# A change to a kernel

A Trainium2 kernel in raw Bass. Each change is traced through the code before it is run; then its result is given, and at the end why.

## The inputs

From the reference program:

~~~python
D_MODEL = 1024
BATCH = 1
SEQ = 256
DEPTH = 2
N_A_LAYERS = DEPTH // 2
N_B_LAYERS = DEPTH - N_A_LAYERS
LRU_WIDTH = 1280
LRU_BLOCK = 256
LRU_HEADS = LRU_WIDTH // LRU_BLOCK
CONV_WIDTH = 4
LRU_C = 8.0
N_HEADS = 8
N_KV_HEADS = 4
HEAD_DIM = 128
KV_GROUP = N_HEADS // N_KV_HEADS
MOBA_BLOCK = 256
MOBA_TOPK = 3
Q_CHUNK = 16
REL_BUCKETS = 32
REL_MAX_DIST = 128
D_FF = -(-8 * D_MODEL // (3 * 256)) * 256
RMS_EPS = 1e-6
NEG_INF = -1e30
PLE_DIM = 256
D_MIX = D_MODEL
MLA_HEADS = 8
MLA_NOPE = 64
MLA_ROPE = 32
MLA_V = 64
Q_LORA = 256
KV_LORA = 128
DIL_HEADS = 8
DIL_HEAD_DIM = 64
DIL_CONFIGS = ((128, 1), (512, 4), (2048, 16))
D_FF_2 = 2816
MACARON = 0.5
ROPE_THETA = 10000.0
EPS = 1e-6
Q_BLOCK = 128
NEG = -1e30
N_NORMS = 8
MLA_WIDTH = MLA_HEADS * MLA_V
DIL_WIDTH = DIL_HEADS * DIL_HEAD_DIM
N_IN = Q_LORA + KV_LORA + MLA_ROPE + 3 * DIL_WIDTH
_drawn_inputs = setup_inputs
def setup_inputs(seed=0):
    out = dict(first_inputs(seed))
    for name, value in second_inputs(seed + 1).items():
        if name != "x":
            out[name + "_2"] = value
    return out
def setup_inputs(seed=0):
    import zlib
    import numpy as np
    out = dict(_drawn_inputs(seed))
    spreads = {}
    factors = {'norm_mix': 8.0,
     'norm_ffn': 6.23,
     'lru_b_gates': 8.0,
     'kv_mod_b': 3.214,
     'kv_norm': 8.0,
     'rel_bias': 3.537,
     'q_norm_2': 8.0,
     'kv_norm_2': 4.403,
     'group_out_norm_2': 3.312}
    for name, (base, spread) in spreads.items():
        noise = np.random.default_rng([zlib.crc32(name.encode()), seed]).standard_normal(out[name].shape)
        drawn = base * np.exp(spread * noise) if base else spread * noise
        out[name] = __import__('jax').numpy.asarray(drawn.astype(out[name].dtype))
    for name, factor in factors.items():
        out[name] = (out[name] * factor).astype(out[name].dtype)
    return out
~~~

## The kernel

This version passes the check below. Parts that the changes do not touch are left out, as marked.

~~~python
import math
from contextlib import ExitStack
import numpy as np
import concourse.bass as bass
from concourse import mybir
F32 = mybir.dt.float32
F32R = mybir.dt.float32r
I32 = mybir.dt.int32
ALU = mybir.AluOpType
ACT = mybir.ActivationFunctionType
P = 128
S = 256
D = 1024
CH = D // P
# ... lines 15 to 17 left out
LCH = LRU // P
LHEADS = 5
HEADS = 8
# ... lines 21 to 47 left out
RING = 3
MOD_GROUPS = 7
MOD_RING = 2
G_MIX0, G_A0, G_B0, G_KV, G_MIX1, G_A1, G_B1 = range(MOD_GROUPS)
N_MIX0, N_FFN0, N_KV, N_FFN1, N_FIN = range(5)
L_PRE1, L_POST1, L_PREMIX, L_QLAT, L_KVLAT, L_GMLA, L_GDIL, L_POSTMIX, L_PRE2, L_POST2, L_PREPLE, L_POSTPLE = range(12)
# ... lines 54 to 56 left out
APPLY_CHUNKS = [CH] * 5 + [8, 8, 2, 1, 4, 4, 8, 8] * LAYERS2
def before(counts, n):
    return sum(counts[:n])
def norm2(l, k):
    return 5 + 12 * l + k
def apply2(l, k):
    return 5 + 8 * l + k
def norm_at(n):
    return {L_KVLAT: 2, L_GDIL: 4}.get((n - 5) % 12, 0) if n >= 5 else 0
def base2(l, k=0):
    return B_L2 + l * PER_L2 + k
# ... lines 68 to 74 stand in the diff
    COL_AT[_name] = _n
    _n += _k
NCOLS = _n
def build(nc, stream, mods, x_t, cols_d, onehot, rb_t, masks, pos, p_t, out_t):
    scratch = nc.dram_tensor("bias_rows", (HEADS, P, 512), F32, kind="Internal").ap()
    with ExitStack() as ctx:
        def sb(name, shape, dt=F32):
            return ctx.enter_context(nc.sbuf_tensor(name, shape, dt))
        def sem(name):
            return ctx.enter_context(nc.semaphore(name))
        bank = [ctx.enter_context(nc.psum_tensor(f"bank{i}", [P, 512], F32)) for i in range(8)]
# ... lines 86 to 106 left out
        shared = sb("shared", [P, 4 * 2048])
        mod_raw = shared[:, 0:4096].rearrange("p (r n) -> p r n", r=2)
        mod_acc = shared[:, 4096:8192].rearrange("p (r n) -> p r n", r=2)
        f = shared[:, 0:2048].rearrange("p (c s) -> p c s", c=CH)
# ... lines 111 to 121 stand in the diff
            v = work[:, at:at + n]
            if len(shape) == 2:
                v = v.rearrange("p (a b) -> p a b", a=shape[0])
            elif len(shape) == 3:
                v = v.rearrange("p (a b c) -> p a b c", a=shape[0], b=shape[1])
            return v
        y_br = area(0, LCH, S)
        xc = area(2560, LCH, S)
        r_g = area(5120, LCH, S)
        i_g = area(7680, LCH, S)
        rbb = area(5120, HEADS, P)
        bias_rows = area(6144, HEADS, 512)
        onehot_sb = area(10240, 512)
        gate_s = area(0, 2, 512)
        hid = area(1024, 2, 512)
        q_a = area(0, CH, S)
# ... lines 138 to 160 stand in the diff
        xp = sb("xp", [P, 2, 2, S + 3])
        rb_sb = sb("rb_sb", [32, HEADS])
        def col(name, k):
            return cols[:, COL_AT[name] + k:COL_AT[name] + k + 1]
        def modcol(g, k):
            return modc[:, 16 * g + k:16 * g + k + 1]
        s_cols, s_x, s_rb, s_oh = sem("cols_landed"), sem("x_landed"), sem("rb_landed"), sem("onehot_landed")
        landed = [sem(f"slab_landed{r}") for r in range(RING)]
        mod_landed = [sem(f"mod_landed{r}") for r in range(MOD_RING)]
        s_late = sem("late_landed")
        s_rows = sem("bias_rows_stored")
        s_bias = sem("bias_landed")
        s_out = sem("out_stored")
        hi_ready, lo_ready, slab_done = sem("hi_ready"), sem("lo_ready"), sem("slab_done")
        bank_done = sem("bank_done")
        sq_ready, stat_ready, var_ready, rs0_ready = sem("sq_ready"), sem("stat_ready"), sem("var_ready"), sem("rs0_ready")
        newton, rstd_ready = sem("newton"), sem("rstd_ready")
        nt_ready, nh_ready, nl_ready = sem("normed_ready"), sem("normed_hi_ready"), sem("normed_lo_ready")
        x_ready, f_ready, f_scaled = sem("x_ready"), sem("f_ready"), sem("f_scaled")
        silu_done, hid_done, hh_ready, hl_ready = sem("silu_done"), sem("hid_done"), sem("hid_hi_ready"), sem("hid_lo_ready")
        const_ready = sem("const_ready")
        ident0 = sem("ident_zeroed")
        rbb_ready = sem("rbb_ready")
        row_mm, row_ev = sem("bias_row_made"), sem("bias_row_copied")
        cs_ready = sem("cs_ready")
        mod_step, mod_red, modc_ready = sem("mod_step"), sem("mod_reduced"), sem("modc_ready")
        acc_zero = sem("acc_zero")
        scale_ready = sem("scale_ready")
        half_ready = sem("half_ready")
        lam_act, lam_dve = sem("lambda_act"), sem("lambda_dve")
        pad_zero = sem("pad_zero")
        xbr_ready, conv_step, conv_done, y_ready = sem("xbr_copied"), sem("conv_step"), sem("conv_done"), sem("gelu_ready")
        xch_ready, xcl_ready = sem("conv_hi_ready"), sem("conv_lo_ready")
        gate_done, gates_ready = sem("gates_made"), sem("gates_ready")
        bi_ready, decay_ready = sem("gated_input_ready"), sem("decay_ready")
        mult2_step, mult2_ready, mult_ready = sem("mult2_step"), sem("mult2_ready"), sem("mult_ready")
        scan_step, z_ready, zh_ready, zl_ready = sem("scan_step"), sem("z_ready"), sem("z_hi_ready"), sem("z_lo_ready")
# ... lines 198 to 203 stand in the diff
        pg_ready = sem("ple_gate_ready")
        block = ctx.enter_context(nc.Block())
        U_LRU, U_FFN0, U_MOBA, U_FFN1, U_FIN = range(5)
        def u2(l, k):
# ... lines 208 to 210 left out
        def _(sp):
# ... lines 212 to 215 left out
            with sp.Fori(1, SLABS // RING) as i:
                for r in range(RING):
                    src = stream[bass.ds(i * RING + r, 1)].rearrange("a p n -> p (a n)")
                    split = sp.snap(i * RING + (r - RING + 1))
                    sp.wait_ge(lo_ready, split)
                    sp.dma_start(raw[:, r, :], src).then_inc(landed[r], 16)
# ... lines 222 to 229 left out
        def _(pool):
# ... lines 231 to 239 left out
            with pool.Fori(1, 8 * MOD_GROUPS // MOD_RING) as i:
                for r in range(MOD_RING):
                    src = mods[bass.ds(i * MOD_RING + r, 1)].rearrange("a p n -> p (a n)")
                    used = pool.snap(i * MOD_RING + (r - MOD_RING + 1))
                    pool.wait_ge(mod_step, used)
                    pool.dma_start(mod_raw[:, r, :], src).then_inc(mod_landed[r], 16)
            pool.wait_ge(mod_red, MOD_GROUPS)
# ... lines 247 to 252 stand in the diff
                pe.matmul(out, w_h, v_h, start=start, stop=False, skip_group_check=True)
                pe.matmul(out, w_h, v_l, start=False, stop=False, skip_group_check=True)
                return pe.matmul(out, w_l, v_h, start=False, stop=stop, skip_group_check=True)
# ... lines 256 to 304 left out
            def ffn(i, b, ap):
                f0 = FJ * i
                def group(j, ready, slot, chunk_ready=None, j_par=None):
                    par = j_par
                    for k, out in enumerate((bank[par], bank[2 + par])):
# ... lines 310 to 312 left out
                        feature_slab(slot + k, out, chunk_ready if k == 0 else None).then_inc(slab_done, 1)
                def down(j, ready, slot, par, first=False, last=False):
                    pe.wait_ge(lo_ready, ready)
                    pe.wait_ge(hl_ready, j + (f0 + 1))
                    sums_slab(slot, hid_hi[:, par], hid_lo[:, par], first, last).then_inc(slab_done, 1)
# ... lines 318 to 328 left out
            def attention(heads, qk, pv, o0):
                n = len(heads)
                def score(k):
                    if k >= 2:
                        pe.wait_ge(sc_done, heads[k] - 1)
# ... lines 334 to 337 left out
                            mm = pe.matmul(out, lhs, rhs, start=(t == 0 and i == 0), stop=(i == len(parts) - 1), skip_group_check=True)
                    mm.then_inc(qk_done, 1)
                def turn(k):
# ... lines 341 to 347 stand in the diff
                def weigh(k):
                    pe.wait_ge(pt_done, heads[k] + 1)
# ... lines 350 to 356 stand in the diff
                    if 0 <= k < n:
                        turn(k)
                    if k >= 1:
# ... lines 360 to 371 left out
            for i in range(10):
                s = B_WIN + i
                need_slab(s)
                if i in (0, 1):
                    pe.wait_ge(row_ev, HEADS)
# ... lines 377 to 380 left out
                feature_slab(s, bank[i % 4], before(APPLY_CHUNKS, A_MIX0) if i == 0 else None).then_inc(slab_done, 1)
            for hd in range(LHEADS):
# ... lines 383 to 386 left out
                for k in range(2):
# ... lines 388 to 394 left out
                    mm.then_inc(slab_done if k == 1 and hd in GATE_ENDS else gate_done, 1)
# ... lines 396 to 398 left out
            for i in range(LHEADS):
                need_slab(B_LOUT + i)
                pe.wait_ge(zl_ready, i + 1)
                sums_slab(B_LOUT + i, a_hi[:, 2 * i:2 * i + 2], a_lo[:, 2 * i:2 * i + 2], i == 0, i == LHEADS - 1).then_inc(slab_done, 1)
# ... lines 403 to 407 left out
            for i in range(4):
# ... lines 409 to 415 left out
                mm.then_inc(slab_done, 1)
            for i in range(4):
                need_slab(B_Q + i)
                pe.wait_ge(qkv_act, i + 1)
                feature_slab(B_Q + i, bank[i], before(APPLY_CHUNKS, A_MIX1) if i == 0 else None).then_inc(slab_done, 1)
            pe.wait_ge(qkv_act, 8)
# ... lines 422 to 426 left out
            for i in range(4):
                need_slab(B_O + i)
                pe.wait_ge(o_done, 2 * i + 2 if i else HEADS)
                sums_slab(B_O + i, a_hi[:, 2 * i:2 * i + 2], a_lo[:, 2 * i:2 * i + 2], i == 0, i == 3).then_inc(slab_done, 1)
# ... lines 431 to 433 left out
            for l in range(LAYERS2):
# ... lines 435 to 439 left out
                d0, c0 = 8 * l, 8 + 8 * l
                for i in range(8):
                    need_slab(b + i)
                    if i in (4, 5, 6, 7):
                        pe.wait_ge(qkv_dve, d0 + i - 3)
# ... lines 445 to 448 left out
                    mm.then_inc(slab_done, 1)
# ... lines 450 to 455 left out
                pe.wait_ge(qkv_dve, d0 + 5)
                feature_slab(sC, bank[0], None, 1, P).then_inc(up_done, 1)
                at = before(APPLY_CHUNKS, apply2(l, LA_KVLAT))
                pe.wait_ge(nl_ready, at + 1)
                pe.wait_ge(qkv_dve, d0 + 6)
                lat_h, lat_l = hid_hi[:, 0, 0, :], hid_lo[:, 0, 0, :]
                for k in range(2):
                    if k == 1:
                        pe.wait_ge(qkv_act, c0 + 1)
# ... lines 465 to 468 left out
                for t in range(2):
                    wh, wl = weights(sC, 1024 + 512, 512)
                    tk = slice(t * P, (t + 1) * P)
# ... lines 472 to 474 left out
                mm.then_inc(slab_done, 1)
                need_slab(sQ)
                at = before(APPLY_CHUNKS, apply2(l, LA_QLAT))
                pe.wait_ge(nl_ready, at + 2)
                pe.wait_ge(qkv_act, c0 + 2)
                for k, out in enumerate((bank[3], bank[6], bank[7], bank[0])):
                    if k == 3:
                        pe.wait_ge(qkv_dve, d0 + 7)
# ... lines 483 to 488 left out
                mm.then_inc(slab_done, 1)
                pe.wait_ge(qkv_act, c0 + 8)
                pe.wait_ge(qkv_dve, d0 + 8)
                def qk(k, t):
# ... lines 493 to 503 stand in the diff
                    r = slice(64 * (h % 2), 64 * (h % 2) + 64)
                    gate = 8 + 8 * l + k // 2 - 1 if k >= 4 and k % 2 == 0 else None
                    return lambda kt: v[:, kt, h * 64:(h + 1) * 64], bank[4 + (k // 2) % 2][r, 0:256], gate
                attention([HEADS + 16 * l + k for k in range(16)], qk, pv, 0)
                norm_stat(norm2(l, L_GMLA), 0)
                norm_stat(norm2(l, L_GDIL), 1)
                for i in range(4):
                    need_slab(base2(l, M_OUT) + i)
                    pe.wait_ge(nl_ready, before(APPLY_CHUNKS, apply2(l, LA_GMLA)) + 2 * i + 2)
                    sums_slab(base2(l, M_OUT) + i, a_hi[:, 2 * i:2 * i + 2], a_lo[:, 2 * i:2 * i + 2], i == 0, i == 3).then_inc(slab_done, 1)
# ... lines 514 to 524 left out
                mm.then_inc(slab_done, 1)
                norm_stat(norm2(l, L_PREPLE), 1)
                for i in range(4):
# ... lines 528 to 530 left out
                    feature_slab(base2(l, M_PGATE) + i, bank[i], before(APPLY_CHUNKS, apply2(l, LA_PREPLE)) if i == 0 else None).then_inc(slab_done, 1)
                norm_stat(norm2(l, L_POSTPLE), 0)
        @block.scalar
        def _(act):
            made = [0]
            def split_to(n):
                for s in range(made[0], min(n, SLABS)):
                    act.wait_ge(landed[s % RING], 16 * (s // RING + 1))
                    if s >= RING:
                        act.wait_ge(slab_done, s - RING + 1)
                    act.copy(w_hi[:, s % RING, :], raw[:, s % RING, :]).then_inc(hi_ready, 1)
                made[0] = max(made[0], min(n, SLABS))
            def squares(n, src, ready):
                for c in range(NORM_CHUNKS[n]):
                    ready(c)
                    act.activation(sq[:, norm_at(n) + c, :], src(c), ACT.Square).then_inc(sq_ready, 1)
# ... lines 547 to 549 left out
            def normed_hi(ap, out, shift=None, free=None, at=0):
                if free is not None:
                    act.wait_ge(slab_done, free)
                for c in range(APPLY_CHUNKS[ap]):
                    act.wait_ge(nt_ready, before(APPLY_CHUNKS, ap) + c + 1)
                    if shift is None:
                        ins = act.copy(out(c), sq[:, at + c, :])
                    else:
                        ins = act.activation(out(c), sq[:, c, :], ACT.Identity, bias=shift(c))
                    ins.then_inc(nh_ready, 1)
# ... lines 560 to 619 left out
            for i in range(5):
# ... lines 621 to 626 left out
                sums = bank[i % 4]
                act.copy(xp[:, i % 2, :, 3:S + 3], sums[:, :].rearrange("p (c s) -> p c s", c=2))
                for m in range(2):
                    c = 2 * i + m
                    ins = act.activation(xc[:, c, :], sums[:, m * S:(m + 1) * S], ACT.Identity,
                                         scale=col("conv_w", 3 * LCH + c), bias=col("conv_b", c))
                ins.then_inc(xbr_ready, 1)
                split_to(s + 4)
            for i in range(5):
                s = B_WIN + 5 + i
                act.wait_ge(slab_done, s + 1)
# ... lines 638 to 640 left out
            act.wait_ge(slab_done, B_GATE)
            for hd in range(LHEADS):
                act.wait_ge(conv_done, hd + 1)
                act.copy(a_hi[:, 2 * hd:2 * hd + 2, :], xc[:, 2 * hd:2 * hd + 2, :]).then_inc(xch_ready, 1)
            act.wait_ge(s_rows, 16)
            for hd in range(LHEADS):
                for k, dst in enumerate((r_g, i_g)):
                    if k == 1 and hd in GATE_ENDS:
                        act.wait_ge(slab_done, B_GATE + hd // 2 + 1)
                    else:
                        act.wait_ge(gate_done, 2 * hd + k + 1 - sum(h < hd for h in GATE_ENDS))
                    for m in range(2):
                        c = 2 * hd + m
                        ins = act.activation(dst[:, c, :], bank[(2 * hd + k) % 4][:, m * S:(m + 1) * S], ACT.Sigmoid,
                                             bias=col("b_gates", k * LCH + c))
                    ins.then_inc(gates_ready, 1)
            act.wait_ge(lam_dve, LAM_STEPS)
            for hd in range(LHEADS):
                act.wait_ge(bi_ready, hd + 1)
                for c in (2 * hd, 2 * hd + 1):
                    act.activation(xc[:, c, :], r_g[:, c, :], ACT.Exp, scale=lam[:, 6, c:c + 1])
                    ins = act.activation(r_g[:, c, :], r_g[:, c, :], ACT.Tanh, scale=lam[:, 7, c:c + 1])
                ins.then_inc(decay_ready, 1)
# ... lines 664 to 667 left out
            for hd in range(LHEADS):
                act.wait_ge(z_ready, hd + 1)
                act.copy(a_hi[:, 2 * hd:2 * hd + 2, :], i_g[:, 2 * hd:2 * hd + 2, :]).then_inc(zh_ready, 1)
# ... lines 671 to 683 left out
            for i in range(4):
                act.wait_ge(slab_done, B_KV + i + 1)
                dst = k_a[:, 2 * i:2 * i + 2, :] if i < 2 else v_a[:, :, 256 * (i - 2):256 * (i - 1)]
                act.copy(dst, bank[i][:, :].rearrange("p (c s) -> p c s", c=2)).then_inc(qkv_act, 1)
# ... lines 688 to 690 left out
            for i in range(4):
                act.wait_ge(slab_done, B_Q + i + 1)
                act.activation(q_a[:, 2 * i:2 * i + 2, :], bank[i][:, :].rearrange("p (c s) -> p c s", c=2), ACT.Copy,
                               scale=P ** -0.5).then_inc(qkv_act, 1)
                split_to(B_Q + i + 4)
            def attention(heads, copy_out=None):
                n = len(heads)
                def exps(k):
                    h = heads[k]
# ... lines 700 to 706 stand in the diff
                    ins.then_inc(exp_done, 1)
                def turned(k):
                    h = heads[k]
# ... lines 710 to 716 stand in the diff
                    if k + 2 < n:
                        exps(k + 2)
                    if copy_out is not None and k >= 1:
                        copy_out(k - 1)
            def moba_out(h):
                act.wait_ge(pv_done, h + 1)
                act.copy(a_hi[:, h, :], bank[4 + h % 2][:, 0:256]).then_inc(oh_done, 1)
            attention(list(range(HEADS)), moba_out)
# ... lines 725 to 736 left out
            for l in range(LAYERS2):
# ... lines 738 to 740 left out
                if l == 0:
                    for k in range(4):
                        act.wait_ge(trig_step, TRIG_AT[k])
                        act.activation(rope[:, k, :], red[:, k % 2, :], ACT.Sin).then_inc(trig_act, 1)
# ... lines 745 to 748 left out
                x_norm(norm2(l, L_PREMIX), u2(l, 0))
                normed_hi(apply2(l, LA_PREMIX), a_out)
                split_to(b + 3)
                c0, d0 = 8 + 8 * l, 8 * l
# ... lines 753 to 762 stand in the diff
                rsqrt(norm2(l, L_KVLAT))
                normed_hi(apply2(l, LA_KVLAT), lambda c: hid_hi[:, 0, 0, :], at=2)
                act.wait_ge(slab_done, b + 8)
                act.copy(v_dil[:, :, 256:512], bank[3][:, :].rearrange("p (c s) -> p c s", c=2)).then_inc(qkv_act, 1)
                split_to(b + 11)
                for k in range(2):
                    act.wait_ge(up_done, UP2 * l + 2 + k)
                    act.copy(k_nope[:, 2 * k:2 * k + 2, :], bank[1 + k][:, :].rearrange("p (c s) -> p c s", c=2)).then_inc(qkv_act, 1)
                act.wait_ge(up_done, UP2 * l + 4)
                act.copy(v_mla[:, 0, :], bank[4][:, :]).then_inc(qkv_act, 1)
                act.wait_ge(slab_done, b + 9)
                act.copy(v_mla[:, 1, :], bank[5][:, :]).then_inc(qkv_act, 1)
# ... lines 775 to 782 stand in the diff
                o0 = 8 + 8 * l
                squares(norm2(l, L_GMLA), lambda c: f[:, c, :], lambda c: act.wait_ge(o_done, o0 + 8))
                squares(norm2(l, L_GDIL), lambda c: f[:, 4 + c, :], lambda c: None)
# ... lines 786 to 788 left out
                normed_hi(apply2(l, LA_GDIL), lambda c: a_hi[:, 4 + c, :], at=4)
# ... lines 790 to 796 left out
                act.wait_ge(slab_done, bf + 3 * FJ)
                act.copy(hid_hi[:, 1], ptok[:, l]).then_inc(ph_ready, 1)
# ... lines 799 to 803 left out
                for i in range(4):
                    act.wait_ge(slab_done, base2(l, M_PGATE) + i + 1)
# ... lines 806 to 811 left out
        def _(dve):
# ... lines 813 to 815 left out
            def split_to(n):
                for s in range(made[0], min(n, SLABS)):
                    dve.wait_ge(hi_ready, s + 1)
                    dve.tensor_tensor(w_lo[:, s % RING, :], raw[:, s % RING, :], w_hi[:, s % RING, :].bitcast(F32),
                                      ALU.subtract).then_inc(lo_ready, 1)
                made[0] = max(made[0], min(n, SLABS))
            def mod(g, kc):
# ... lines 823 to 825 left out
                if kc == 0:
                    if g >= 2:
                        dve.wait_ge(mod_red, g - 1)
                    ins = dve.tensor_scalar(acc, mod_raw[:, s % MOD_RING, :], cs[:, 0:1], None, ALU.mult)
                else:
                    dve.wait_ge(mod_step, s)
                    ins = dve.scalar_tensor_tensor(out=acc, in0=mod_raw[:, s % MOD_RING, :], scalar=cs[:, kc:kc + 1], in1=acc,
                                                   op0=ALU.mult, op1=ALU.add)
                ins.then_inc(mod_step, 1)
                steps[0] += 1
            def mod_columns(g, b):
                dve.wait_ge(mod_red, g + 1)
                at = COL_AT["mod_b"] + 16 * g
                dve.tensor_tensor(modc[:, 16 * g:16 * g + 16], bank[b][:, 0:16], cols[:, at:at + 16], ALU.add).then_inc(modc_ready, 1)
            def scale_of(k, g, at, gain):
                dve.wait_ge(modc_ready, g + 1)
                dve.scalar_tensor_tensor(out=scale1[:, CH * k:CH * k + CH], in0=modc[:, 16 * g + at:16 * g + at + CH], scalar=1.0,
                                         in1=cols[:, gain:gain + CH], op0=ALU.add, op1=ALU.mult).then_inc(scale_ready, 1)
            def root(n, b, features):
                dve.wait_ge(stat_ready, n + 1)
                dve.tensor_scalar(var[:, :], bank[b][:, 0:S], 1.0 / features, EPS, ALU.mult, ALU.add).then_inc(var_ready, 1)
                dve.wait_ge(rs0_ready, n + 1)
                dve.scalar_tensor_tensor(out=nwt[:, :], in0=rs0[:, :], scalar=-0.5, in1=rs0[:, :], op0=ALU.mult, op1=ALU.mult).then_inc(newton, 1)
# ... lines 849 to 853 left out
            def normed(ap, n, src, gain, hi, lo, shift=None, at=0):
                a0, m = before(APPLY_CHUNKS, ap), APPLY_CHUNKS[ap]
                def low(c):
                    dve.wait_ge(nh_ready, a0 + c + 1)
                    if shift is None:
                        ins = dve.tensor_tensor(lo(c), sq[:, at + c, :], hi(c).bitcast(F32), ALU.subtract)
                    else:
                        ins = dve.scalar_tensor_tensor(out=lo(c), in0=sq[:, at + c, :], scalar=shift(c), in1=hi(c).bitcast(F32),
# ... lines 862 to 961 left out
            at = COL_AT["lambda"]
# ... lines 963 to 967 left out
            for l in range(LAYERS2):
                for k in range(2):
                    at = COL_AT["gains2"] + 64 * l + CH * (1 + 4 * k)
# ... lines 971 to 977 left out
            for i in range(5):
                s = B_WIN + i
                dve.wait_ge(xbr_ready, i + 1)
                for k in range(3):
                    for m in range(2):
# ... lines 983 to 985 left out
                        ins = dve.scalar_tensor_tensor(out=xc[:, c, :], in0=xp[:, i % 2, m, k:k + S], scalar=col("conv_w", k * LCH + c),
# ... lines 987 to 994 left out
            for hd in range(LHEADS):
                dve.wait_ge(xch_ready, hd + 1)
                dve.tensor_tensor(a_lo[:, 2 * hd:2 * hd + 2, :], xc[:, 2 * hd:2 * hd + 2, :], a_hi[:, 2 * hd:2 * hd + 2, :].bitcast(F32),
                                  ALU.subtract).then_inc(xcl_ready, 1)
            for hd in range(LHEADS):
                h2 = slice(2 * hd, 2 * hd + 2)
                dve.wait_ge(gates_ready, 2 * hd + 2)
                dve.tensor_tensor(i_g[:, h2, :], i_g[:, h2, :], xc[:, h2, :], ALU.mult).then_inc(bi_ready, 1)
# ... lines 1003 to 1007 left out
            for hd in range(LHEADS):
                h2, tmp = slice(2 * hd, 2 * hd + 2), sq[:, 2 * (hd % 4):2 * (hd % 4) + 2, :]
                dve.wait_ge(decay_ready, hd + 1)
                dve.tensor_tensor(tmp, xc[:, h2, :], xc[:, h2, :], ALU.mult).then_inc(mult2_step, 1)
                dve.wait_ge(mult2_step, hd + 1)
                dve.scalar_tensor_tensor(out=r_g[:, h2, :], in0=tmp, scalar=1.0, in1=r_g[:, h2, :], op0=ALU.add, op1=ALU.mult).then_inc(mult2_ready, 1)
            def z_low(hd):
                h2 = slice(2 * hd, 2 * hd + 2)
                dve.wait_ge(zh_ready, hd + 1)
                dve.tensor_tensor(a_lo[:, h2, :], i_g[:, h2, :], a_hi[:, h2, :].bitcast(F32), ALU.subtract).then_inc(zl_ready, 1)
            for hd in range(LHEADS):
                h2 = slice(2 * hd, 2 * hd + 2)
                dve.wait_ge(mult_ready, hd + 1)
                dve.tensor_tensor(i_g[:, h2, :], i_g[:, h2, :], r_g[:, h2, :], ALU.mult).then_inc(scan_step, 1)
                dve.wait_ge(scan_step, 2 * hd + 1)
                for c in (2 * hd, 2 * hd + 1):
                    ins = dve.tensor_tensor_scan(r_g[:, c, :], xc[:, c, :], i_g[:, c, :], 0.0, ALU.mult, ALU.add)
                ins.then_inc(scan_step, 1)
                dve.wait_ge(scan_step, 2 * hd + 2)
                dve.tensor_tensor(i_g[:, h2, :], r_g[:, h2, :], y_br[:, h2, :], ALU.mult).then_inc(z_ready, 1)
# ... lines 1028 to 1055 left out
            def attention(heads, add, copy_out):
                n = len(heads)
                def scores(k):
                    h = heads[k]
# ... lines 1060 to 1073 stand in the diff
                    for t, (lo, hi) in enumerate(((0, P), (P, 384))):
                        ins = dve.tensor_scalar(pr[:, h % 2, lo:hi], pr[:, h % 2, lo:hi], rsum[:, h % 2, t:t + 1], None, ALU.mult)
                    ins.then_inc(pn_done, 1)
                for k in range(-3, n + 1):
# ... lines 1078 to 1083 left out
            def moba_out(h):
                dve.wait_ge(oh_done, h + 1)
                dve.tensor_tensor(a_lo[:, h, :], bank[4 + h % 2][:, 0:256], a_hi[:, h, :].bitcast(F32), ALU.subtract).then_inc(o_done, 1)
# ... lines 1087 to 1105 left out
            for c in range(CH):
                dve.scalar_tensor_tensor(out=x[:, c, :], in0=x[:, c, :], scalar=col("final_norm", c), in1=rstd[:, N_FIN % 2, :],
                                         op0=ALU.mult, op1=ALU.mult).then_inc(x_ready, 1)
# ... lines 1109 to 1112 left out
            def post(l, k, n, b, gain):
                root(n, b, D)
                p = 4 * l + k
                def add(c):
                    dve.wait_ge(f_scaled, CH * p + c + 1)
                    dve.tensor_tensor(x[:, c, :], x[:, c, :], f[:, c, :], ALU.add).then_inc(x_ready, 1)
                for c in range(CH):
                    dve.scalar_tensor_tensor(out=f[:, c, :], in0=f[:, c, :], scalar=gain(c), in1=rstd[:, n % 2, :],
                                             op0=ALU.mult, op1=ALU.mult).then_inc(f_scaled, 1)
# ... lines 1122 to 1126 left out
            def link(ins):
                trig[0] += 1
                ins.then_inc(trig_step, 1)
                dve.wait_ge(trig_step, trig[0])
            def rope_tables():
                dve.wait_ge(s_late, 48)
                link(dve.tensor_copy(pos_f, pos_i))
                for kind, inv in enumerate(("inv_mla", "inv_dil")):
                    link(dve.tensor_scalar(ang, pos_f, col(inv, 0), None, ALU.mult))
                    for k in range(2):
# ... lines 1137 to 1139 left out
                        link(dve.tensor_scalar(t, ang, 1.0 / TWO_PI, 0.25 if k == 0 else 0.0, ALU.mult, ALU.add))
                        link(dve.tensor_scalar(t, t, MAGIC, -MAGIC, ALU.add, ALU.add))
                        link(dve.scalar_tensor_tensor(out=r, in0=t, scalar=-C1, in1=ang, op0=ALU.mult, op1=ALU.add))
                        link(dve.scalar_tensor_tensor(out=r, in0=t, scalar=-C2, in1=r, op0=ALU.mult, op1=ALU.add))
                        link(dve.scalar_tensor_tensor(out=r, in0=t, scalar=-C3, in1=r, op0=ALU.mult, op1=ALU.add))
                        link(dve.tensor_scalar(r, r, math.pi / 2 if k == 0 else 0.0, PI_SAFE, ALU.add, ALU.min))
                        link(dve.tensor_scalar(r, r, -PI_SAFE, None, ALU.max))
# ... lines 1147 to 1152 stand in the diff
                ins.then_inc(rope_step, 1)
                return n_rope[0]
            def scaled(out, src, scale, table):
                return rlink(dve.scalar_tensor_tensor(out=out, in0=src, scalar=scale, in1=table, op0=ALU.mult, op1=ALU.mult))
            def place_free(taken):
# ... lines 1158 to 1174 stand in the diff
                split_to(base2(l) + 3)
                if l == 0:
                    rope_tables()
                ffn(2 + 2 * l, base2(l))
                b = base2(l, M_MIX)
                split_to(b + 2)
                take_sums(l, 0, 4 + 3 * l, b - 1)
                dve.wait_ge(half_ready, 2 * LAYERS2)
                post(l, 0, norm2(l, L_POST1), 0, lambda c: half_g[:, 16 * l + c:16 * l + c + 1])
                root(norm2(l, L_PREMIX), 1, D)
# ... lines 1185 to 1191 stand in the diff
                dve.wait_ge(slab_done, b + 2)
                scaled(kr, bank[1][:, S:2 * S], 1.0, rope[:, 0, :])
                dve.tensor_copy(kv_lat[:, 0, :], bank[1][:, 0:S]).then_inc(qkv_dve, 1)
# ... lines 1195 to 1201 stand in the diff
                       lambda c: a_hi[:, 8 + c, :], lambda c: a_lo[:, 8 + c, :])
                split_to(b + 10)
                root(norm2(l, L_KVLAT), 7, P)
                normed(apply2(l, LA_KVLAT), norm2(l, L_KVLAT), lambda c: kv_lat[:, c, :], lambda c: col("kv_norm2", l + c),
                       lambda c: hid_hi[:, 0, 0, :], lambda c: hid_lo[:, 0, 0, :], None, 2)
                split_to(b + 11)
                dve.wait_ge(up_done, UP2 * l + 1)
# ... lines 1209 to 1215 stand in the diff
                for m in range(2):
                    scaled(rt[:, m, :], bank[7][:, m * S:(m + 1) * S], 96 ** -0.5, rope[:, 0, :])
                for m in range(2):
                    n = scaled(rt[:, 2 + m, :], bank[0][:, m * S:(m + 1) * S], 96 ** -0.5, rope[:, 1, :])
                dve.wait_ge(rope_step, n)
                dve.tensor_tensor(q_rope[:, :, :], rt[:, 0:2, :], rt[:, 2:4, :], ALU.add).then_inc(qkv_dve, 1)
                split_to(b + 13)
                def pair_out(k):
                    if k % 2:
                        h = HEADS + 16 * l + k
                        dve.wait_ge(pv_done, h + 1)
                        dve.tensor_copy(f[:, (k // 2 + 4) % 8, :], bank[4 + (k // 2) % 2][:, 0:256]).then_inc(o_done, 1)
# ... lines 1228 to 1242 left out
                dve.tensor_tensor(hid_lo[:, 1], ptok[:, l], hid_hi[:, 1].bitcast(F32), ALU.subtract).then_inc(pl_ready, 1)
# ... lines 1244 to 1246 left out
                root(norm2(l, L_PREPLE), 1, D)
                normed(apply2(l, LA_PREPLE), norm2(l, L_PREPLE), x_src, gain2(l, 6), a_h, a_l)
                split_to(bf + 3 * FJ + 4)
                for i in range(4):
                    dve.wait_ge(pg_ready, 4 * l + i + 1)
                    dve.tensor_tensor(f[:, 2 * i:2 * i + 2, :].rearrange("p c s -> p (c s)"), bank[4 + i][:, :], gate_s[:, i % 2, :],
                                      ALU.mult).then_inc(f_ready, 1)
# ... lines 1254 to 1260 stand in the diff
TRIG_AT = [9, 16, 24, 31]
UP2 = 6
def conv_count(i, k, m):
    return 5 * i + 2 * k + m + 1
def wide(w):
    return w.reshape(-1, P, w.shape[1]).transpose(1, 0, 2).reshape(P, -1)
def stream_slabs(a):
    win = a["lru_w_in"][0]
    for at in (LRU, 0):
# ... lines 1270 to 1276 left out
    for w in (a["w_kv"], a["attn_w_q"][0]):
        for i in range(4):
            yield wide(w[:, 256 * i:256 * (i + 1)])
    yield from tall(a["attn_w_o"][0])
    yield from ffn_slabs(a["ffn_w_gate"][1], a["ffn_w_up"][1], a["ffn_w_down"][1])
    for l in range(LAYERS2):
        yield from ffn_slabs(a["ffn_gate_2"][l, 0], a["ffn_up_2"][l, 0], a["ffn_down_2"][l, 0])
        w = a["w_in_2"][l]
        kr, rot = w[:, 384:416], np.concatenate([w[:, 400:416], w[:, 384:400]], axis=1)
# ... lines 1286 to 1294 stand in the diff
        yield np.concatenate([wide(np.concatenate([rot] * 4, axis=1)), up], axis=1)
        q = a["w_q_up_2"][l].reshape(256, HEADS, 96)
        slots = [4 * c + next(h for h in range(4) if rope_slot(h) == s) for c in range(2) for s in range(4)]
        pairs = q[:, slots, 64:]
        turned = np.concatenate([pairs[:, :, 16:], pairs[:, :, :16]], axis=2)
        yield wide(np.concatenate([q[:, :, :64].reshape(256, 512), pairs.reshape(256, 256), turned.reshape(256, 256)], axis=1))
        yield from tall(a["w_out_2"][l])
        yield from ffn_slabs(a["ffn_gate_2"][l, 1], a["ffn_up_2"][l, 1], a["ffn_down_2"][l, 1])
# ... lines 1303 to 1320 left out
    for pair in ([0], [1], [2], [3, 4], [5], [6]):
# ... lines 1322 to 1324 left out
def columns(a):
    def cut(v):
        return v.reshape(-1, P).T
    inv_m = (10000.0 ** (-np.arange(0, 32, 2, dtype=np.float32) / np.float32(32))).astype(np.float32)
    inv_d = (10000.0 ** (-np.arange(0, 64, 2, dtype=np.float32) / np.float32(64))).astype(np.float32)
    parts = {
        "c": cut(a["c"]), "norm_mix": cut(a["norm_mix"]), "norm_ffn": cut(a["norm_ffn"]), "kv_norm": cut(a["kv_norm"]),
        "final_norm": cut(a["final_norm"]), "gains2": cut(a["norm_gains_2"]), "q_norm2": cut(a["q_norm_2"]),
        "kv_norm2": cut(a["kv_norm_2"]), "group2": cut(a["group_out_norm_2"]), "conv_w": cut(a["lru_conv_w"]),
        "conv_b": cut(a["lru_conv_b"]), "b_gates": cut(a["lru_b_gates"]), "lambda": cut(a["lru_lambda"]),
# ... lines 1335 to 1340 stand in the diff
    return np.ascontiguousarray(np.concatenate([parts[n] for n, _ in COLS], axis=1))
def bucket(dist):
    if dist < 16:
        return dist
    return min(16 + int(math.log(dist / 16) / math.log(8) * 16 + 1e-9), 31)
def shape_constants():
    onehot = np.zeros((33, 512), np.float32)
# ... lines 1348 to 1390 left out
~~~

## The check

Each version is built for the chip and then run in the instruction-level simulator with its race detector on. The run must end, and the outputs must be finite and agree with the reference within bounds. A version can fail by a data race, a semaphore race, a deadlock, NaN or inf, wrong values, a read of memory that it has not written, or a refusal by the build. The simulator fills memory that was never written with NaN and refuses most reads of bytes that still belong to an earlier tile. The race detector takes semaphore waits and drains, with what follows from them, as order. Queue order serves between TensorE's matmuls and transposes, except in the row-tile case below; on another engine it does not order a compute instruction's write after an earlier compute instruction's read, whatever the distance. It also counts as data races, when nothing orders them, two engines on one PSUM bank and 32-partition quadrant, reads included; two matmuls from different row tiles of one tiling mode into one bank and quadrant; and two Pool instructions in which different Q7 cores both read or both write the same 16 partitions, the cores being counted from each operand's start partition. A wait on an engine's compute instruction covers its earlier compute instructions. Most reads of SBUF or PSUM bytes last written under another tensor's name are refused, padding included.

## Change 1, to the kernel above

~~~diff
--- before.py
+++ after.py
@@ -68,7 +68,7 @@
 COLS = [("c", CH), ("norm_mix", 2 * CH), ("norm_ffn", 2 * CH), ("kv_norm", CH), ("final_norm", CH),
         ("gains2", LAYERS2 * 8 * CH), ("q_norm2", LAYERS2 * 2), ("kv_norm2", LAYERS2), ("group2", LAYERS2 * CH),
         ("conv_w", 4 * LCH), ("conv_b", LCH), ("b_gates", 2 * LCH), ("lambda", LCH), ("mod_b", MOD_GROUPS * 16),
-        ("inv_mla", 1), ("inv_dil", 1), ("sign_mla", 1)]
+        ("inv_mla", 1), ("inv_dil", 1), ("sign_mla", 1), ("sign_dil", 1)]
 COL_AT = {}
 _n = 0
 for _name, _k in COLS:
@@ -111,11 +111,8 @@
         rope = shared[:, 2048:3072].rearrange("p (k s) -> p k s", k=4)
         mask = shared[:, 3072:3840].rearrange("p (k s) -> p k s", k=2)
         ptok = shared[:, 3840:4864].rearrange("p (l c s) -> p l c s", l=2, c=2)
-        pos_i = shared[:, 4864:5120].bitcast(I32)
-        pos_f = shared[:, 5120:5376]
-        ang = shared[:, 5376:5632]
-        turn = shared[:, 5632:6144].rearrange("p (k s) -> p k s", k=2)
-        red = shared[:, 6144:6656].rearrange("p (k s) -> p k s", k=2)
+        kr_m = shared[:, 4864:5888].rearrange("p (h s) -> p h s", h=4)
+        q_dil = shared[:, 6144:8192].rearrange("p (h s) -> p h s", h=HEADS)
         work = sb("work", [P, 10752])
         def area(at, *shape):
             n = int(np.prod(shape))
@@ -138,23 +135,25 @@
         k_a = area(2048, KVH, S)
         v_a = area(3072, 2, 512)
         bias = area(7168, HEADS, 384)
-        q_dil = area(0, 4, S)
-        k_dil = area(1024, 4, S)
+        k_dil = area(0, 4, S)
+        k_nope = area(1024, 4, S)
         v_dil = area(2048, 2, 512)
-        q_nope = area(3072, 4, S)
-        q_rope = area(4096, 2, S)
-        k_nope = area(4608, 4, S)
-        v_mla = area(5632, 2, 512)
-        q_lat = area(8960, 2, S)
-        kv_lat = area(9472, 1, S)
-        kr = area(9728, S)
+        v_mla = area(3072, 2, 512)
+        q_lat = area(6400, 2, S)
+        kv_lat = area(6912, 1, S)
+        kr = area(7168, S)
+        q_nope = area(7424, HEADS, S)
+        q_rope = area(9472, 2, S)
+        swap = area(9984, 512)
         sc = area(4096, 2, 384)
         prob = area(4864, 2, 384)
         prob_t = area(5632, 2, 384)
-        sc2 = area(6656, 2, 384)
-        prob2 = area(7424, 2, 384)
-        prob_t2 = area(8192, 2, 384)
-        rt = area(6656, 4, S)
+        rt = area(4096, 4, S)
+        pos_i = area(4096, S).bitcast(I32)
+        pos_f = area(4352, S)
+        ang = area(4608, S)
+        turn = area(4864, 2, S)
+        red = area(5376, 2, S)
         nmax = sb("nmax", [P, 2, 2])
         ssum = sb("ssum", [P, 2, 2])
         rsum = sb("rsum", [P, 2, 2])
@@ -198,6 +197,7 @@
         qkv_act, qkv_dve, rope_step = sem("qkv_copied_act"), sem("qkv_copied_dve"), sem("rope_step")
         qk_done, sc_done, exp_done, rs_done, pn_done = sem("qk_done"), sem("scores_done"), sem("exp_done"), sem("rsum_done"), sem("probs_done")
         tr_done, pt_done, pv_done, o_done, oh_done = sem("probs_turned"), sem("probs_t_done"), sem("pv_done"), sem("o_done"), sem("o_hi_done")
+        rows_zero, swap_ready = sem("rows_zeroed"), sem("halves_exchanged")
         up_done = sem("latent_up_done")
         trig_step, trig_act, rope_ready = sem("trig_step"), sem("trig_act"), sem("rope_ready")
         ph_ready, pl_ready = sem("p_hi_ready"), sem("p_lo_ready")
@@ -247,6 +247,9 @@
             pool.dma_start(mask, masks.rearrange("k p s -> p k s")).then_inc(s_late, 16)
             pool.dma_start(pos_i, pos).then_inc(s_late, 16)
             pool.dma_start(ptok, p_t.rearrange("l (c p) s -> p l c s", p=P)).then_inc(s_late, 16)
+            pool.wait_ge(o_done, HEADS)
+            for zeroed in (kr_m, q_dil, q_nope):
+                nc.gpsimd.memset(zeroed, 0.0).then_inc(rows_zero, 1)
         @block.tensor
         def _(pe):
             def product(out, w_h, w_l, v_h, v_l, start, stop):
@@ -341,7 +344,7 @@
                     pe.wait_ge(pn_done, heads[k] + 1)
                     if k >= 2:
                         pe.wait_ge(pt_done, heads[k] - 1)
-                    pr = (prob if heads[k] < HEADS else prob2)[:, heads[k] % 2]
+                    pr = prob[:, heads[k] % 2]
                     for t in range(3):
                         mm = pe.transpose(bank[2 + k % 2][:, t * P:(t + 1) * P], pr[:, t * P:(t + 1) * P], ident[:, :])
                     mm.then_inc(tr_done, 1)
@@ -350,7 +353,7 @@
                     lhs, out, gate = pv(k)
                     if gate is not None:
                         pe.wait_ge(o_done, gate)
-                    pt = (prob_t if heads[k] < HEADS else prob_t2)[:, heads[k] % 2]
+                    pt = prob_t[:, heads[k] % 2]
                     pe.matmul(out[:, 0:256], lhs(0), pt[:, 0:256], start=True, stop=False, skip_group_check=True)
                     pe.matmul(out[:, 128:256], lhs(1), pt[:, 256:384], start=False, stop=True, skip_group_check=True).then_inc(pv_done, 1)
                 for k in range(-3, n + 1):
@@ -493,11 +496,8 @@
                     tk, keys = slice(t * P, (t + 1) * P), slice(0, P * (t + 1))
                     h = k % HEADS
                     if k < HEADS:
-                        r, g = slice(32 * (h % 4), 32 * (h % 4) + 32), 2 * (h // 4)
-                        return [(q_dil[r, g + i, tk], k_dil[r, g + i, keys]) for i in range(2)]
-                    r = slice(64 * (h % 2), 64 * (h % 2) + 64)
-                    at = 32 * rope_slot(h)
-                    return [(q_nope[r, h // 2, tk], k_nope[r, h // 2, keys]), (q_rope[at:at + 32, h // 4, tk], kr[at:at + 32, keys])]
+                        return [(q_dil[:, h, tk], k_dil[:, h // 2, keys])]
+                    return [(q_nope[:, h, tk], k_nope[:, h // 2, keys]), (q_rope[:, h // 4, tk], kr_m[:, rope_slot(h), keys])]
                 def pv(k):
                     h = k % HEADS
                     v = v_dil if k < HEADS else v_mla
@@ -700,7 +700,7 @@
                     act.wait_ge(sc_done, h + 1)
                     if k >= 2:
                         act.wait_ge(tr_done, h - 1)
-                    src, dst = (sc, prob) if h < HEADS else (sc2, prob2)
+                    src, dst = sc, prob
                     for t, (lo, hi) in enumerate(((0, P), (P, 384))):
                         ins = act.activation(dst[:, h % 2, lo:hi], src[:, h % 2, lo:hi], ACT.Exp, scale=-1.0,
                                              bias=nmax[:, h % 2, t:t + 1], accum_out=ssum[:, h % 2, t:t + 1])
@@ -710,7 +710,7 @@
                     act.wait_ge(tr_done, h + 1)
                     if k >= 2:
                         act.wait_ge(pv_done, h - 1)
-                    act.copy((prob_t if h < HEADS else prob_t2)[:, h % 2, :], bank[2 + k % 2][:, 0:384]).then_inc(pt_done, 1)
+                    act.copy(prob_t[:, h % 2, :], bank[2 + k % 2][:, 0:384]).then_inc(pt_done, 1)
                 for k in range(-2, n + 1):
                     if 0 <= k < n:
                         turned(k)
@@ -753,10 +753,18 @@
                 split_to(b + 4)
                 squares(norm2(l, L_QLAT), lambda c: q_lat[:, c, :], lambda c: act.wait_ge(qkv_dve, d0 + 1))
                 split_to(b + 5)
-                split_to(b + 9)
+                squares(norm2(l, L_KVLAT), lambda c: kv_lat[:, c, :], lambda c: act.wait_ge(qkv_dve, d0 + 2))
+                for i in range(4):
+                    act.wait_ge(slab_done, b + 3 + i)
+                    if i:
+                        act.wait_ge(qkv_dve, d0 + 2 + i)
+                    for q in range(4):
+                        ins = act.copy(swap[32 * (q ^ 1):32 * (q ^ 1) + 32, :], bank[(2 + i) % 4][32 * q:32 * q + 32, :])
+                    ins.then_inc(swap_ready, 1)
+                    split_to(b + 6 + i)
                 rsqrt(norm2(l, L_QLAT))
                 normed_hi(apply2(l, LA_QLAT), lambda c: a_hi[:, 8 + c, :])
-                squares(norm2(l, L_KVLAT), lambda c: kv_lat[:, c, :], lambda c: act.wait_ge(qkv_dve, d0 + 2))
+                act.wait_ge(rows_zero, 3)
                 act.wait_ge(slab_done, b + 7)
                 act.copy(v_dil[:, :, 0:256], bank[2][:, :].rearrange("p (c s) -> p c s", c=2)).then_inc(qkv_act, 1)
                 split_to(b + 10)
@@ -775,8 +783,10 @@
                 split_to(b + 12)
                 for k, src in enumerate((bank[3], bank[6])):
                     act.wait_ge(up_done, UP2 * l + 5 + k)
-                    act.activation(q_nope[:, 2 * k:2 * k + 2, :], src[:, :].rearrange("p (c s) -> p c s", c=2), ACT.Copy,
-                                   scale=96 ** -0.5).then_inc(qkv_act, 1)
+                    for m in range(2):
+                        ins = act.activation(q_nope[64 * m:64 * m + 64, 4 * k + m:4 * k + 4:2, :],
+                                             src[64 * m:64 * m + 64, :].rearrange("p (c s) -> p c s", c=2), ACT.Copy, scale=96 ** -0.5)
+                    ins.then_inc(qkv_act, 1)
                 act.wait_ge(slab_done, b + 10)
                 split_to(b + 13)
                 attention([HEADS + 16 * l + k for k in range(16)])
@@ -1060,14 +1070,14 @@
                     dve.wait_ge(qk_done, h + 1)
                     if k >= 2:
                         dve.wait_ge(exp_done, h - 1)
-                    dst = sc if h < HEADS else sc2
+                    dst = sc
                     for t, (lo, hi) in enumerate(((0, P), (P, 384))):
                         ins = dve.tensor_tensor_reduce(dst[:, h % 2, lo:hi], bank[k % 2][:, lo:hi], add(k)[:, lo:hi], -1.0, 3.0e38,
                                                        ALU.add, ALU.min, nmax[:, h % 2, t:t + 1])
                     ins.then_inc(sc_done, 1)
                 def normalise(k):
                     h = heads[k]
-                    pr = prob if h < HEADS else prob2
+                    pr = prob
                     dve.wait_ge(exp_done, h + 1)
                     dve.reciprocal(rsum[:, h % 2, :], ssum[:, h % 2, :]).then_inc(rs_done, 1)
                     dve.wait_ge(rs_done, h + 1)
@@ -1147,6 +1157,7 @@
                         assert trig[0] == TRIG_AT[2 * kind + k]
                 dve.wait_ge(trig_act, 4)
                 dve.tensor_scalar(rope[:, 1, :], rope[:, 1, :], col("sign_mla", 0), None, ALU.mult).then_inc(rope_ready, 1)
+                dve.tensor_scalar(rope[:, 3, :], rope[:, 3, :], col("sign_dil", 0), None, ALU.mult).then_inc(rope_ready, 1)
             n_rope = [0]
             def rlink(ins):
                 n_rope[0] += 1
@@ -1158,17 +1169,21 @@
                 if n_rope[0]:
                     dve.wait_ge(rope_step, n_rope[0])
                     dve.wait_ge(qkv_dve, taken)
-            def rope_dilated(dst, g, sums, scale, taken):
-                va, vb = sums[:, 0:S], sums[:, S:2 * S]
+            def rope_dilated(dst, g, sums, scale, taken, swaps):
+                pair = lambda v: v.rearrange("p (c s) -> p c s", c=2)
+                both = lambda k: rope[:, k:k + 1, :].to_broadcast([P, 2, S])
                 place_free(taken)
-                scaled(rt[:, 0, :], va, scale, rope[:, 2, :])
-                scaled(rt[:, 1, :], vb, scale, rope[:, 3, :])
-                n = scaled(rt[:, 2, :], vb, scale, rope[:, 2, :])
-                n = scaled(rt[:, 3, :], va, scale, rope[:, 3, :])
-                dve.wait_ge(rope_step, n - 2)
-                rlink(dve.tensor_tensor(dst[:, 2 * g, :], rt[:, 0, :], rt[:, 1, :], ALU.subtract))
+                scaled(rt[:, 0:2, :], pair(sums[:, :]), scale, both(2))
+                dve.wait_ge(swap_ready, swaps)
+                n = scaled(rt[:, 2:4, :], pair(swap), scale, both(3))
                 dve.wait_ge(rope_step, n)
-                dve.tensor_tensor(dst[:, 2 * g + 1, :], rt[:, 2, :], rt[:, 3, :], ALU.add).then_inc(qkv_dve, 1)
+                if dst is k_dil:
+                    dve.tensor_tensor(dst[:, 2 * g:2 * g + 2, :], rt[:, 0:2, :], rt[:, 2:4, :], ALU.add).then_inc(qkv_dve, 1)
+                    return
+                for m in range(2):
+                    r = slice(64 * m, 64 * m + 64)
+                    ins = dve.tensor_tensor(dst[r, 4 * g + m:4 * g + 4:2, :], rt[r, 0:2, :], rt[r, 2:4, :], ALU.add)
+                ins.then_inc(qkv_dve, 1)
             for l in range(LAYERS2):
                 root(norm2(l, L_PRE1), 1, D)
                 normed(apply2(l, LA_PRE1), norm2(l, L_PRE1), x_src, gain2(l, 0), a_h, a_l)
@@ -1185,7 +1200,8 @@
                 normed(apply2(l, LA_PREMIX), norm2(l, L_PREMIX), x_src, gain2(l, 2), a_h, a_l)
                 split_to(b + 3)
                 d0 = 8 * l
-                dve.wait_ge(rope_ready, 1)
+                dve.wait_ge(rope_ready, 2)
+                dve.wait_ge(rows_zero, 3)
                 dve.wait_ge(slab_done, b + 1)
                 dve.tensor_copy(q_lat[:, :, :].rearrange("p c s -> p (c s)"), bank[0][:, :]).then_inc(qkv_dve, 1)
                 split_to(b + 4)
@@ -1195,7 +1211,7 @@
                 split_to(b + 5)
                 for i in range(4):
                     dve.wait_ge(slab_done, b + 3 + i)
-                    rope_dilated(q_dil if i < 2 else k_dil, i % 2, bank[(2 + i) % 4], 64 ** -0.5 if i < 2 else 1.0, d0 + 2 + i)
+                    rope_dilated(q_dil if i < 2 else k_dil, i % 2, bank[(2 + i) % 4], 64 ** -0.5 if i < 2 else 1.0, d0 + 2 + i, 4 * l + i + 1)
                     split_to(b + 6 + i)
                 root(norm2(l, L_QLAT), 6, 256)
                 normed(apply2(l, LA_QLAT), norm2(l, L_QLAT), lambda c: q_lat[:, c, :], lambda c: col("q_norm2", 2 * l + c),
@@ -1209,7 +1225,10 @@
                 place_free(d0 + 6)
                 n = scaled(rt[:, 0, :], bank[0][:, 0:S], 1.0, rope[:, 1, :])
                 dve.wait_ge(rope_step, n)
-                dve.tensor_tensor(kr, kr, rt[:, 0, :], ALU.add).then_inc(qkv_dve, 1)
+                for h in range(4):
+                    r = slice(32 * h, 32 * h + 32)
+                    ins = dve.tensor_tensor(kr_m[r, h, :], kr[r, :], rt[r, 0, :], ALU.add)
+                ins.then_inc(qkv_dve, 1)
                 split_to(b + 12)
                 dve.wait_ge(slab_done, b + 10)
                 place_free(d0 + 7)
@@ -1254,7 +1273,7 @@
                     split_to(base2(l, M_PGATE) + i + 4)
                 post(l, 3, norm2(l, L_POSTPLE), 0, gain2(l, 7))
 def rope_slot(h):
-    return h % 4 // 2 + 2 * (h % 2)
+    return h % 4
 GATE_ENDS = (1, 3, 4)
 ATANH_LAST = 17
 LAM_STEPS = 5 + (ATANH_LAST - 3) // 2 + 5
@@ -1286,9 +1305,8 @@
         yield wide(w[:, 0:256])
         yield wide(np.concatenate([w[:, 256:384]] + [kr] * 4, axis=1))
         for part in range(2):
-            v = w[:, 416 + 512 * part:416 + 512 * (part + 1)].reshape(D, 2, 4, 2, 32)
             for g in range(2):
-                yield wide(v[:, g].transpose(0, 2, 1, 3).reshape(D, 256))
+                yield wide(w[:, 416 + 512 * part + 256 * g:416 + 512 * part + 256 * (g + 1)])
         for i in range(2):
             yield wide(w[:, 1440 + 256 * i:1440 + 256 * (i + 1)])
         up = a["w_kv_up_2"][l].reshape(P, HEADS, 2, 64).transpose(0, 2, 1, 3).reshape(P, 1024)
@@ -1335,6 +1353,7 @@
         "mod_b": np.concatenate([cut(a["mod_b"][0]), cut(a["kv_mod_b"]), cut(a["mod_b"][1])], axis=1),
         "inv_mla": np.tile(inv_m, 8)[:, None], "inv_dil": np.tile(inv_d, 4)[:, None],
         "sign_mla": np.tile(np.repeat(np.array([-1.0, 1.0], np.float32), 16), 4)[:, None],
+        "sign_dil": np.tile(np.repeat(np.array([-1.0, 1.0], np.float32), 32), 2)[:, None],
     }
     for n, k in COLS:
         assert parts[n].shape == (P, k), (n, parts[n].shape, k)
~~~

### Trace

1. The hunks, in order.
 - COLS gains `sign_dil`, one column.
 - `shared`: `kr_m` at 4864:5888 and `q_dil` at 6144:8192 replace `pos_i`, `pos_f`, `ang`, `turn` and `red`.
 - `work`: `k_dil`, `k_nope`, `v_mla`, the latents, `kr`, `q_nope` and `q_rope` move; `swap` is new at 9984:10496; `rt` and the trig scratch share 4096 upward; `sc2`, `prob2` and `prob_t2` go.
 - New semaphores: `rows_zero` and `swap_ready`.
 - Pool: three memsets after `o_done` 8.
 - PE: single probability buffers; full 128-row score products.
 - ACT: single buffers; KVLAT squares earlier; a `swap` copy loop on banks 2, 3, 0, 1; `q_nope` written in half-partition pieces.
 - DVE: single `sc` and `prob`; a sign on `rope[:, 3]`; `rope_dilated` rewritten; `rows_zero` wait; `kr_m` in four pieces.
 - Host: `rope_slot`, plain column order for q and k, `sign_dil`.

2. Columns and host order. `sign_dil` is repeat([-1, 1], 32) tiled 2, so 128 rows, matching `("sign_dil", 1)`. Each 256-wide slab gives two output chunks of 128 rows, that is, two heads of 64 rows per chunk. Exchanging 32-row halves maps quadrant q to q^1, so row 0..31 receives the second half, times -sin; row 32..63 receives the first half, times +sin. That is the rotation. Closed.

3. Head indices. For `q_dil` with g=0, m=0, `dst[0:64, 0:4:2]` is heads 0 and 2, from chunks 0 and 1; m=1 starts at 1 and gives heads 1 and 3 on rows 64..127. g=1 gives 4..7. Scores use `k_dil[:, h // 2]` with the unused half of `q_dil` zero. For `kr_m`, slot h%4 holds rows 32h only, the rest being zeroed, against `q_rope[:, h // 4]` packed by slot. `q_nope` follows the same pairing: head 4k+m and 4k+m+2. The values agree.

4. Space in `work`, with S=256. `k_dil` 0:1024, `k_nope` 1024:2048, `v_dil` 2048:3072, `v_mla` 3072:4096, `sc` 4096:4864, `prob` 4864:5632, `prob_t` 5632:6400, `q_lat` 6400:6912, `kv_lat` 6912:7168, `kr` 7168:7424, `q_nope` 7424:9472, `q_rope` 9472:9984, `swap` 9984:10496 of 10752. No overlap beyond `rt` (4096:5120) with `sc` and `prob`, which come later. Closed.

5. Pool zeroing. Do the memsets meet earlier users? `q_nope` covers part of `bias` (7168:10240), last read by MoBA scores on DVE, and DVE's `o_done` 8 comes after them. `kr_m` and `q_dil` lie on `mod_acc`, whose reduction is behind `mod_red` 7. DVE and ACT both wait `rows_zero` 3 before their first rows are written, and the zero rows are not written again in layer 1. Closed.

6. `pos_i` is now `work[4096:4352]`. Pool issues its DMA right after `pool.wait_ge(mod_red, MOD_GROUPS)`, and before `pool.wait_ge(o_done, HEADS)`. The same bytes are `sc` 4096:4864 in MoBA, and xc chunk 6 (2560 + 6*256 = 4096) in the LRU. DVE reads `pos_i` only in `rope_tables`, after MoBA, behind `s_late` 48. Does anything order the DMA after MoBA's `sc` writes? The position of the seventh `mod_red` could, and the PE lines that raise it are left out. If it is raised before MoBA, the DMA write and the writes to `sc` conflict or the positions are lost. This remains a serious suspicion, not decided by the printed lines.

7. The `swap` loop against `rope_dilated`. Trip l=0, i=0, bank 2:
 - ACT: `act.wait_ge(slab_done, b + 3 + i)`, no `qkv_dve` wait beyond the earlier d0+2, then four copies from `bank[2][32 * q:32 * q + 32, :]`, then `swap_ready` 1.
 - DVE: `dve.wait_ge(slab_done, b + 3 + i)`, then `place_free(d0 + 2)`, which waits for DVE's own `rope_step` and `qkv_dve`; then `scaled(rt[:, 0:2, :], pair(sums[:, :]), scale, both(2))`, which reads all of bank 2.
 `dve.wait_ge(swap_ready, swaps)` stands after that read. Is there another link putting one of these reads before the other?

8. Candidate links for the same trip. ACT's `split_to(b + 6 + i)` follows the copies, so its `hi_ready` would cover them, but DVE's matching `split_to(b + 6 + i)` follows `rope_dilated`. DVE's previous `split_to(b + 5)` needs only ACT's `split_to(b + 5)`, which precedes the copies. In the other direction, ACT's next wait on DVE is `qkv_dve` d0+3, at i=1. So neither read is ordered.

9. Trip i=1, bank 3: ACT waits `slab_done` b+4 and `qkv_dve` d0+3; DVE waits the same slab and `place_free(d0 + 3)`. Those waits cover trip 0 only, protecting `swap` from overwrite while DVE reads it. The reads of bank 3 are again free of each other. Trip 3, bank 1, with d0+5, is alike, and layer 1 repeats the pattern with d0=8.

10. Do concurrent reads matter? The Trainium skill's PSUM page says two different engines on one bank and 32-partition quadrant at the same time collide, reads against reads included, and the check counts this. DVE's read spans all four quadrants and ACT's copies visit each one, so the quadrants do meet. The suspicion stands as a fault.

11. Remaining places. Later readers of these banks do not undo it. The ACT copy from partition 32q to 32(q^1) starts at quadrant boundaries with 32 rows each. Step-2 head slices keep dim 0 as the partitions. DVE `both(k)` is a zero-step broadcast of a source. `kr_m` inputs `kr` and `rt` start in the same quadrant in each piece. No refusal is visible here.

12. Forecast. The ACT `swap` copies and the first `scaled` in `rope_dilated` read one PSUM bank with no order between them, in every one of the eight trips; that is independent of hidden lines. The `pos_i` placement could give an earlier fault, and unordered writes there would be of the same kind. A data race is expected first.

Verdict before the run: it fails with a data race (chance of passing: 4 in 100).

### Result

The version failed with a data race.

~~~text
PsumBankConflict: PSUM bank conflict (core 0): DVE READ(bank2) and the earlier Activation READ(bank2) both use PSUM bank 2, partitions 0-31, and nothing orders them: the earlier instruction is Activation instruction #465 and engine DVE is only synchronized with Activation instructions through #463.
Prior Instruction I-10217 : ACT TensorCopy wait:S[slab_done]>=132 out=[dt.float32@work_set+354048:[[10752, 32], [1, 512]]] in=[dt.float32@bank2_set:[[512, 32], [1, 512]]] 
Current Instruction I-12588 : DVE TensorScalarPtr wait:S[qkv_copied_dve]>=2 out=[dt.float32@work_set+4096:[[10752, 128], [1, 512]]] in=[dt.float32@bank2_set:[[512, 128], [1, 512]], 0.125, dt.float32@shared_set+2560:[[8192, 128], [0, 2], [1, 256]]] op0=AluOpType.mult reverse0=False op1=AluOpType.mult reverse1=False apply_transpose=False is_tensor_scalar_addr=False is_scalar_tensor_tensor=True is_tensor_tensor_scan=False negate_second_output=False  update:S[rope_step]++1
~~~

## Trying a fix

Steps 7 to 9 found it. Activation #465 (I-10217) is ACT's bank 2 `swap` copy, waiting `slab_done` 132; I-12588 is the first `scaled`, with `qkv_dve` 2 and scale 0.125. DVE knows ACT only through #463. `swap_ready` must precede that read in all trips.

~~~diff
--- before.py
+++ after.py
@@ -1174,6 +1174,6 @@
                 both = lambda k: rope[:, k:k + 1, :].to_broadcast([P, 2, S])
                 place_free(taken)
+                dve.wait_ge(swap_ready, swaps)
                 scaled(rt[:, 0:2, :], pair(sums[:, :]), scale, both(2))
-                dve.wait_ge(swap_ready, swaps)
                 n = scaled(rt[:, 2:4, :], pair(swap), scale, both(3))
                 dve.wait_ge(rope_step, n)
~~~

The moved wait puts each DVE bank read behind all four ACT copies of that trip; banks 2, 3, 0 and 1 share the helper. No count changes. ACT's trip needs only DVE's earlier trips, so no cycle arises. PE's reuse waits on `qkv_dve` now cover both readers. The `pos_i` load of step 6 remains the main risk, though the simulator reached this bank conflict without naming it. Chance of passing: 77 in 100.

The patched version passed the check.

The pass bears the cause out; the patched version was not run on a chip. It cures the fault: each bank has one reader at a time. It gives up the overlap of the first `scaled` with ACT's copies. The forecast's "PE's reuse waits on `qkv_dve` now cover both readers" misdates this: `swap_ready` was already waited for before DVE raised `qkv_dve`, so they covered both before the patch.

## Why change 1 failed

The deciding rule is in the PSUM page of the Trainium skill and in the check's statement: two engines on one bank and 32-partition quadrant must be ordered, reads included. Before the change DVE alone read these four banks in the dilated trips.

A chip would be exposed as well: the page reports that simultaneous ScalarE and VectorE reads raise `PSUM_COLLISION` and mostly return wrong data. Whether the two overlap in time here was not run.

The trace in hindsight. The forecast was right, and steps 7 to 10 decided it. Step 12's "in every one of the eight trips" agrees with four trips in each of two layers; the message shows one of them, the first.

Step 6 rested on left-out lines and kept `pos_i` as "a serious suspicion". The patched version leaves `pos_i` at `area(4096, S)` and its DMA unchanged, and it passed, so under the checker this doubt is settled: no fault there.

Step 4's "No overlap beyond `rt` (4096:5120) with `sc` and `prob`" is too narrow. The trig scratch, `pos_i` to `red`, takes 4096:5888 and so also meets `sc`, `prob` and the start of `prob_t`, as well as `rt`. Its "which come later" is incomplete too: MoBA already uses `sc` and `prob` before `rt` is written. The passing run shows no fault from either.

To carry over. When a change brings a second engine to a PSUM bank, check that its accesses and the other engine's to the same 32-partition quadrant of that bank are ordered, in either direction and directly or through other waits, even where both only read. A wait before the use of the copied result does not by itself order the reads of the bank when the engine's own read of the bank stands ahead of that wait.
